# A change to a kernel

A Trainium2 kernel in raw Bass. Each change is traced through the code before it is run; then its result is given, and at the end why.

## The inputs

From the reference program:

~~~python
D_MODEL = 1024
BATCH = 1
SEQ = 512
DEPTH = 2
CTX_LEN = 256
GRID_W = 64
HEAD_DIM = 64
D_MIX = D_MODEL
GROUP_W = D_MIX // 4
Q_BLOCK = 128
ROPE_THETA = 10000.0
NORM_EPS = 1e-6
D_FF = 2816
MLA_HEADS = 4
MLA_Q_RANK = 256
MLA_KV_RANK = 128
MLA_NOPE = 64
MLA_ROPE = 32
MLA_V = 64
RWKV_HEADS = 4
RWKV_N = 64
RWKV_W_LORA = 32
RWKV_A_LORA = 32
RWKV_G_LORA = 64
RWKV_LNX_EPS = 64e-5
NA_HEADS = 4
NA_WIN_R = 8
NA_WIN_C = 16
GQA_Q_HEADS = 4
GQA_KV_HEADS = 2
MLA_COLS = MLA_Q_RANK + MLA_KV_RANK + MLA_ROPE
RWKV_COLS = 3 * GROUP_W + 2 * RWKV_W_LORA + 2 * RWKV_A_LORA + RWKV_G_LORA
NA_COLS = 3 * GROUP_W
GQA_COLS = (GQA_Q_HEADS + 2 * GQA_KV_HEADS) * HEAD_DIM
N_IN_COLS = MLA_COLS + RWKV_COLS + NA_COLS + GQA_COLS
MIX_SPLITS = [MLA_COLS, MLA_COLS + RWKV_COLS, MLA_COLS + RWKV_COLS + NA_COLS]
kernel_name = 'hybrid_parallel_group_diffusion_trunk'
~~~

The reference program's inputs, by name, type and shape:

~~~text
x: float32 [1, 512, 1024]
c: float32 [1, 1024]
ctx: float32 [1, 256, 1024]
c_ctx: float32 [1024]
w_mod: float32 [2, 1024, 9216]
b_mod: float32 [2, 9216]
norm_ffn1: float32 [2, 1024]
ffn1_w_gu: float32 [2, 1024, 5632]
ffn1_w_down: float32 [2, 2816, 1024]
norm_mix: float32 [2, 1024]
w_in: float32 [2, 1024, 2656]
w_out: float32 [2, 1024, 1024]
mla_q_norm: float32 [2, 256]
mla_kv_norm: float32 [2, 128]
mla_w_uq: float32 [2, 256, 384]
mla_w_ukv: float32 [2, 128, 512]
mla_qn: float32 [2, 96]
mla_kn: float32 [2, 96]
rwkv_shift: float32 [2, 2, 960]
rwkv_w0: float32 [2, 2, 256]
rwkv_w2: float32 [2, 2, 32, 256]
rwkv_a0: float32 [2, 2, 256]
rwkv_a2: float32 [2, 2, 32, 256]
rwkv_g2: float32 [2, 64, 256]
rwkv_k_k: float32 [2, 256]
rwkv_k_a: float32 [2, 256]
rwkv_r_k: float32 [2, 4, 64]
rwkv_lnx_g: float32 [2, 256]
rwkv_lnx_b: float32 [2, 256]
na_qn: float32 [2, 64]
na_kn: float32 [2, 64]
na_rpb: float32 [2, 4, 15, 31]
gqa_qn: float32 [2, 64]
gqa_kn: float32 [2, 64]
norm_ffn2: float32 [2, 1024]
ffn2_w_gu: float32 [2, 1024, 5632]
ffn2_w_down: float32 [2, 2816, 1024]
~~~

## The kernel

This version passes the check below. Parts that the changes do not touch are left out, as marked.

~~~python
from contextlib import ExitStack
import numpy as np
import concourse.bass as bass
from concourse import mybir
F32 = mybir.dt.float32
F32R = mybir.dt.float32r
ACT = mybir.ActivationFunctionType
ALU = mybir.AluOpType
AXX = mybir.AxisListType.X
P = 128
D_MODEL, SEQ, CTX, DEPTH, D_FF = 1024, 512, 256, 2, 2816
GRID_W, HEAD = 64, 64
KD = D_MODEL // P
NT = SEQ + CTX
LAT, CTXT = slice(0, SEQ), slice(SEQ, NT)
NF = D_FF // P
NFH = NF // 2
# ... lines 18 to 26 left out
U_QC, U_KV, U_KR, U_RW, U_WA, U_GD, U_NQ, U_NK, U_GQ, U_GK = 0, 2, 3, 4, 10, 11, 12, 14, 16, 18
U_TILES = 19
COLS = {}
# ... lines 30 to 33 left out
    COLS[_name] = (_n, _n + _w)
    _n += _w
NCOL = _n
CONSTS = ["ident", "ones", "ones64", "rot_g", "rot_m", "sel_kr", "ident2"]
class Signal:
    def __init__(self, sem, first=0):
        self.sem, self.base = sem, first
    def at(self, n):
# ... lines 42 to 48 stand in the diff
        R_N = R_H + KD * NT * 4
        R_G = R_N + 2 * KD * NT * 4
        R_W = R_G + 2 * NFH * NT * 4
        R_T = R_W + 6 * NFH * P * 4
        arena_size = nc.sbuf_usable_end - start
        ctx.enter_context(nc.sbuf_tensor("arena", [P, (arena_size - 64) // 4], F32))
        place = {"T": R_T}
        def at(name, shape, off, dt=F32):
            return nc.alloc_sbuf_tensor_at(name, shape, dt, offset=off)
        def tmp(name, shape, dt=F32):
            n = 4 * int(np.prod(shape[1:]))
            t = at(name, shape, place["T"], dt)
            place["T"] += (n + 31) // 32 * 32
            assert place["T"] <= start + arena_size, (name, place["T"])
            return t
        TOK = NT * 4
# ... lines 65 to 80 left out
        K_ = {n: const[:, i, :] for i, n in enumerate(CONSTS)}
        cols_all = tmp("cols", [P, DEPTH, NCOL])
        mod_all = tmp("mod", [P, DEPTH, 2, N_MOD])
        cols, mod = [cols_all[:, i, :] for i in range(DEPTH)], [mod_all[:, i, :, :] for i in range(DEPTH)]
        moda = tmp("moda", [P, 2, KD])
# ... lines 86 to 91 stand in the diff
        silu_g = tmp("silu_g", [P, NT])
# ... lines 93 to 101 stand in the diff
        def sem(name, first=0):
            return Signal(ctx.enter_context(nc.semaphore(name)), first)
# ... lines 104 to 108 left out
        setup_loaded = sem("setup_loaded")
        cond_step, cond_ready = sem("cond_step"), sem("cond_ready")
# ... lines 111 to 116 stand in the diff
                                                               sem("hn_hi_ready"), sem("hn_lo_ready"))
        moda_ready = sem("moda_ready")
# ... lines 119 to 124 left out
        def col(name, j=0, rows=slice(0, P)):
            a = COLS[name][0] + j
            return cols_all[rows, layer[0], a:a + 1]
# ... lines 128 to 147 left out
        def product(pe, s, kt, out, mov_hi, mov_lo, nt, tile_ready=None):
            spans = [(0, 512), (512, NT)] if nt == NT else [(0, 512)]
            for k in range(kt):
                if tile_ready is not None:
                    pe.wait_ge(tile_ready.sem, tile_ready.at(k + 1))
                for w, m in ((w_hi[s], mov_hi), (w_hi[s], mov_lo), (w_lo[s], mov_hi)):
                    for a, b in spans:
                        mm = pe.matmul(out[:, a:b], w[:, k, :], m[:, k, a:b],
# ... lines 156 to 166 stand in the diff
                dve.tensor_tensor(mod[l][:, w, j0:j1],
                                  ps[:, bank, 2 * j0:2 * j1].rearrange("p (j w) -> p w j", w=2)[:, w, :],
                                  cols[l][:, a + j0:a + j1], ALU.add).then_inc(mod_ready.sem, 1)
            n += 2
            dve.wait_ge(mod_ready.sem, mod_ready.at(n))
            for part in (2, 8):
                b0, b1 = max(j0, part * KD), min(j1, (part + 1) * KD)
                if b0 < b1:
                    v = mod[l][:, :, b0:b1]
                    dve.tensor_scalar(v, v, 0.5, None, ALU.mult).then_inc(mod_ready.sem, 1)
# ... lines 177 to 183 stand in the diff
                @block.sync
                def _(sp):
                    sp.dma_start(c_raw[:, :], A["cT"]).then_inc(setup_loaded.sem, 16)
                    sp.dma_start(cols_all[:, :, :], A["cols"]).then_inc(setup_loaded.sem, 16)
                    for i, (a, b) in enumerate(FIRST_LOADS):
                        sp.dma_start(w_mod_first[:, a:b, :],
                                     A["wmod"][0, a:b].rearrange("j p n -> p j n")).then_inc(mod_loaded[i].sem, 16)
                    sp.wait_ge(setup_loaded.sem, 80)
                @block.gpsimd
                def _(pool):
                    for x in lo_ready + block_done + evacuated + [silu_ready, glu_ready]:
                        pool.sem_inc(x.sem, 1)
                    pool.sem_inc(mod_used.sem, MOD_SLOTS)
                    pool.wait_ge(setup_loaded.sem, 80)
                    pool.tensor_tensor(sum_sq[:, :], h[:, 0, :], h[:, 0, :], ALU.mult).then_inc(sq_summed.sem, 1)
                    for k in range(1, KD):
                        pool.tensor_tensor(h_sq[:, :], h[:, k, :], h[:, k, :], ALU.mult).then_inc(h_squared.sem, 1)
                        pool.wait_ge(h_squared.sem, k)
                        pool.wait_ge(sq_summed.sem, k)
                        pool.tensor_tensor(sum_sq[:, :], sum_sq[:, :], h_sq[:, :], ALU.add).then_inc(sq_summed.sem, 1)
                        if k < KD - 1:
                            pool.wait_ge(sq_summed.sem, k + 1)
                @block.scalar
                def _(act):
                    act.dma_start(h[:, :, :], A["xT"]).then_inc(setup_loaded.sem, 16)
                    act.dma_start(const[:, :, :], A["consts"]).then_inc(setup_loaded.sem, 16)
                    act.dma_start(small[:, :], A["small"]).then_inc(setup_loaded.sem, 16)
                    act.wait_ge(setup_loaded.sem, 80)
                    act.activation(cond[:, 0, :], c_raw[:, :], ACT.Tanh, scale=0.5).then_inc(cond_step.sem, 1)
                @block.vector
                def _(dve):
                    dve.wait_ge(cond_step.sem, 1)
                    dve.scalar_tensor_tensor(out=cond[:, 1, :], in0=cond[:, 0, :], scalar=1.0, in1=c_raw[:, :],
# ... lines 217 to 233 stand in the diff
            for i in range(MOD_SLOTS):
                mod_loaded[i].phase_end(16)
        def norm_act(act, nt, between):
# ... lines 237 to 243 left out
            for k in range(KD):
                act.wait_ge(moded_ready.sem, moded_ready.at(k + 1))
                act.activation(hn_hi[:, k, 0:nt], moded[:, k % 2, 0:nt], ACT.Copy).then_inc(hn_hi_ready.sem, 1)
# ... lines 247 to 257 left out
        def square_residual(pool, s, tile, n, summed, first=False):
# ... lines 259 to 276 left out
        def norm_dve(dve, nt, gain, part, between):
# ... lines 278 to 285 left out
            def lo(k):
# ... lines 287 to 316 left out
        def ffn(l, which, nt, mod_plan=None, more=True):
            part = 0 if which == 0 else 6
            gain = "n1" if which == 0 else "n2"
            PER_HALF = NFH + KD // 2
# ... lines 321 to 326 stand in the diff
                uses.append([n + NFH * (i < steps[hf]) + (i < extra[hf]) for i, n in enumerate(uses[-1])])
            def mod_load(sp, slot, column, done):
                sp.wait_ge(mod_used.sem, done)
                sp.dma_start(w_mod[slot][:, :], A["wmod"][ml, column]).then_inc(mod_loaded[slot].sem, 16)
            with nc.Block() as block:
# ... lines 332 to 348 left out
                def _(pool):
                    norm_pool(pool, nt)
                    if more:
                        square_residuals(pool, KD // 2)
                @block.scalar
                def _(act):
                    norm_act(act, nt, lambda: [split_hi(act, s, KD, 0) for s in range(2)])
                    def gate_up(i, half, last):
                        b0 = half * PER_HALF
                        nk = NFH if last else KD
                        split_hi(act, 0, nk, i + (b0 + 1))
                        act.wait_ge(silu_ready.sem, i + silu_ready.at(half * NFH))
                        act.activation(tanh_g[:, 0:nt], ps_slot[0][:, 0:nt], ACT.Tanh,
                                       scale=0.5).then_inc(tanh_ready.sem, 1)
                        split_hi(act, 1, nk, i + (b0 + 1))
                        act.wait_ge(glu_ready.sem, i + glu_ready.at(half * NFH + 1))
                        act.activation(g_hi[:, bass.ds(i, 1), 0:nt].rearrange("p a t -> p (a t)"), glu[:, 0:nt],
                                       ACT.Copy).then_inc(g_hi_ready.sem, 1)
# ... lines 367 to 381 left out
                def _(dve):
                    norm_dve(dve, nt, gain, part, lambda: [split_lo(dve, s, KD, 0) for s in range(2)])
# ... lines 384 to 389 stand in the diff
                                                 in1=ps_slot[0][:, 0:nt], op0=ALU.add,
                                                 op1=ALU.mult).then_inc(silu_ready.sem, 1)
                        split_lo(dve, 1, nk, i + (b0 + 1))
                        dve.wait_ge(silu_ready.sem, i + silu_ready.at(half * NFH + 1))
# ... lines 394 to 396 left out
                        dve.wait_ge(g_hi_ready.sem, i + g_hi_ready.at(half * NFH + 1))
# ... lines 398 to 403 stand in the diff
                            if not last:
                                split_lo(dve, s, NFH, i + (done + 1))
                            elif half == 0:
                                split_lo(dve, s, KD, PER_HALF)
                            add_residual(dve, s, i * 2 + s, nt, part + 2, i + block_done[s].at(done + 1))
                    for half in range(2):
                        with dve.Fori(0, NFH - 1) as i:
# ... lines 411 to 417 stand in the diff
                        down(KD // 2 - 1, half, True)
# ... lines 419 to 428 stand in the diff
                        product(pe, 0, KD, ps_slot[0], hn_hi, hn_lo, nt, hn_lo_ready if first else None)
# ... lines 430 to 437 stand in the diff
                            for s in range(2):
# ... lines 439 to 453 stand in the diff
                                pe.wait_ge(lo_ready[s].sem, i + lo_ready[s].at(b0 + NFH + 1))
                                pe.wait_ge(evacuated[s].sem, i + evacuated[s].at(half * KD // 2))
                                product(pe, s, NFH, ps_slot[s], g_hi, g_lo, nt)
            norm_end()
            stream_end(2 * PER_HALF)
            for x in (tanh_ready, silu_ready, glu_ready, g_hi_ready, g_lo_ready):
                x.phase_end(NF)
            for s in range(2):
                evacuated[s].phase_end(KD)
# ... lines 463 to 468 stand in the diff
        def in_proj(l):
# ... lines 470 to 473 left out
                def _(sp):
                    with sp.Fori(0, pairs) as i:
                        for s in range(2):
                            load_block(sp, s, A["win"][l, i * 2 + s], KD, i)
                @block.gpsimd
                def _(pool):
                    norm_pool(pool, NT)
# ... lines 481 to 503 left out
                def _(dve):
                    norm_dve(dve, NT, "nm", 3, lambda: [split_lo(dve, s, KD, 0) for s in range(2)])
                    with dve.Fori(1, pairs) as i:
                        for s in range(2):
                            split_lo(dve, s, KD, i)
# ... lines 509 to 543 left out
                def _(sp):
                    with sp.Fori(0, pairs) as i:
                        for s in range(2):
                            load_block(sp, s, A["wout"][l, i * 2 + s], KD, i)
                @block.gpsimd
                def _(pool):
                    square_residuals(pool, 0)
                @block.scalar
                def _(act):
                    with act.Fori(0, pairs) as i:
                        for s in range(2):
                            split_hi(act, s, KD, i)
                @block.vector
                def _(dve):
                    for s in range(2):
                        split_lo(dve, s, KD, 0)
                    def step(i, last):
                        for s in range(2):
                            if not last:
                                split_lo(dve, s, KD, i + 1)
                            add_residual(dve, s, i * 2 + s, nt, 5, i + block_done[s].at(1))
                    with dve.Fori(0, pairs - 1) as i:
                        step(i, False)
                    step(pairs - 1, True)
                @block.tensor
                def _(pe):
                    with pe.Fori(0, pairs) as i:
                        for s in range(2):
                            pe.wait_ge(lo_ready[s].sem, i + lo_ready[s].at(1))
                            pe.wait_ge(evacuated[s].sem, i + evacuated[s].at(0))
                            product(pe, s, KD, ps_slot[s], hn_hi, hn_lo, nt)
# ... lines 575 to 594 left out
        mix_loaded = sem("mix_loaded")
        hsq_ready, hms_ready, hln_done, hrstd_ready, hnorm_ready = (sem("hsq_ready"), sem("hms_ready"), sem("hln_done"),
                                                                    sem("hrstd_ready"), sem("hnorm_ready"))
        rot_ready, rot_c_ready, rot_s_ready, roped = sem("rot_ready"), sem("rot_c_ready"), sem("rot_s_ready"), sem("roped")
        proj_ready, proj_copied = sem("proj_ready"), sem("proj_copied")
        def head_norms():
# ... lines 601 to 611 left out
            first = len(out)
# ... lines 613 to 617 left out
        def qkv(l):
            units, first = head_norms()
            groups = (range(0, first), range(first, len(units)))
            roped_units = [n for n, x in enumerate(units) if x[6] is not None]
# ... lines 622 to 628 stand in the diff
                    sp.dma_start(w_mla[:, :], A["mla"][l]).then_inc(mix_loaded.sem, 16)
                    sp.dma_start(rope[:, :, :], A["rope"]).then_inc(mix_loaded.sem, 16)
                    sp.dma_start(bias[:, :, :], A["bias"][l]).then_inc(mix_loaded.sem, 16)
                    sp.wait_ge(mix_loaded.sem, mix_loaded.at(48))
                @block.scalar
                def _(act):
# ... lines 635 to 654 left out
                    for gi, g in enumerate(groups):
# ... lines 656 to 658 left out
                                rstd_of(n - 1)
                        rstd_of(g[-1])
# ... lines 661 to 666 stand in the diff
                                else:
                                    act.activation(v_mla[:, 3 * (m - 8):3 * (m - 7), :].rearrange("p a b -> p (a b)"),
                                                   ps_proj, ACT.Copy).then_inc(proj_copied.sem, 1)
                            act.wait_ge(proj_copied.sem, proj_copied.at(N_PROJ))
                @block.tensor
                def _(pe):
# ... lines 673 to 684 left out
                    def rotate(n):
# ... lines 686 to 690 left out
                        if r >= 2:
                            pe.wait_ge(rot_s_ready.sem, rot_s_ready.at(r - 1))
                        pe.matmul(ps[0:rows.stop, 4 + r % 2, :], rotm, tiles[0][:, LAT], start=True,
                                  stop=True).then_inc(rot_ready.sem, 1)
                    def projections():
                        pe.wait_ge(mix_loaded.sem, mix_loaded.at(48))
# ... lines 697 to 704 stand in the diff
                                    out = ps_proj[0:MLA_D, a:e]
                                    if m < 4:
# ... lines 707 to 720 left out
                    for gi, g in enumerate(groups):
                        for n in g:
                            sums(n)
                            if n > g[0]:
                                rotate(n - 1)
# ... lines 726 to 731 stand in the diff
                    for n in roped_units:
                        r = rope_no[n]
                        tiles, rows, tab = units[n][0], units[n][1], units[n][6]
                        pool.wait_ge(hnorm_ready.sem, hnorm_ready.at(n + 1))
                        if r >= 2:
                            pool.wait_ge(roped.sem, roped.at(r - 1))
                        pool.tensor_tensor(rot_c[rows, r % 2, :], tiles[0][:, LAT], rope[rows, tab, :],
                                           ALU.mult).then_inc(rot_c_ready.sem, 1)
                @block.vector
                def _(dve):
                    dve.wait_ge(mix_loaded.sem, mix_loaded.at(48))
# ... lines 743 to 749 left out
                    def apply_rope(n):
# ... lines 751 to 761 left out
                        dve.tensor_tensor(tiles[0][:, LAT], rot_c[rows, r % 2, :], rot_s[rows, :],
                                          ALU.add).then_inc(roped.sem, 1)
# ... lines 764 to 770 left out
            for x, n in ((mix_loaded, 48), (hsq_ready, sq_no[NU]), (hms_ready, sq_no[NU]), (hln_done, NU),
                         (hrstd_ready, NU), (hnorm_ready, NU), (rot_ready, NR), (rot_c_ready, NR), (rot_s_ready, NR),
                         (roped, NR), (proj_ready, N_PROJ), (proj_copied, N_PROJ)):
                x.phase_end(n)
        scores_ready, biased, max_ready, exp_ready = sem("scores_ready"), sem("scores_biased"), sem("max_ready"), sem("exp_ready")
# ... lines 776 to 781 stand in the diff
            N = len(units)
            ps_s = [psf[:, 0:NT], psf[:, 1024:1024 + NT]]
            ps_t = psf[:, 2048:2048 + NT]
# ... lines 785 to 808 left out
            with nc.Block() as block:
# ... lines 810 to 857 left out
                def _(act):
                    for n in range(N + 3):
# ... lines 860 to 867 left out
                        if 1 <= n <= N:
# ... lines 869 to 873 left out
                            act.activation(probs_t[:, m % 2, k0:NT], ps_t[:, k0:NT], ACT.Copy).then_inc(probs_t_ready.sem, 1)
                        if group_end(n - 3):
                            m = n - 3
                            t, qt = MIX_TILE[units[m][0]], units[m][1]
                            act.wait_ge(o_turned.sem, o_turned.at(m // 4 + 1))
# ... lines 879 to 886 stand in the diff
                            k0, _ = keys(n)
                            dve.wait_ge(scores_ready.sem, scores_ready.at(n + 1))
                            if has_bias(n):
                                b0 = (7 - 2 * qt - 1) * GRID_W
                                dve.tensor_tensor(ps_s[n % 2][:, LAT], ps_s[n % 2][:, LAT], bias[:, hd, b0:b0 + SEQ],
                                                  ALU.add).then_inc(biased.sem, 1)
# ... lines 893 to 909 left out
                        if group_end(n - 3):
                            m = n - 3
                            t, qt = MIX_TILE[units[m][0]], units[m][1]
                            dve.wait_ge(mix_hi_ready.sem, mix_hi_ready.at(m // 4 + 1))
                            dve.tensor_tensor(hn_lo[:, t:t + 2, qt * P:(qt + 1) * P],
                                              ps[:, 6 + m % 2, P:3 * P].rearrange("p (a b) -> p a b", b=P),
                                              hn_hi[:, t:t + 2, qt * P:(qt + 1) * P].bitcast(F32),
# ... lines 917 to 923 stand in the diff
        masks = tmp("masks", [P, 2, N_MASK, P])
        scan_ones = tmp("scan_ones", [P, NT])
        kk_n = tmp("kk_n", [P, 2, NT])
        lora = tmp("lora", [P, 512])
        decay_diag = tmp("decay_diag", [P, NCH, CH])
# ... lines 929 to 935 stand in the diff
        xt_inv = at("xt_inv", [P, UNITS, P], R_G + 2 * TOK)
        ar = at("ar", [P, NTT, 2, P], R_G + 12 * TOK)
# ... lines 938 to 950 left out
        v_rw = at("v_rw", [P, NTT, P], R_W + 10 * TOK)
        y_sum = [at(f"y_sum{i}", [P, NT], R_N + (2 + i) * TOK) for i in range(2)]
# ... lines 953 to 960 stand in the diff
        wkv_scores, wkv_masked = sem("wkv_scores"), sem("wkv_masked")
# ... lines 962 to 968 left out
        def rwkv(l, nt):
            ROUNDS = [(hp, d) for hp in range(2) for d in range(2)]
            SEGS = (LAT, CTXT)
            K_OF, R_OF, V_OF = U_RW + 2, U_RW, U_RW + 4
            slots = [psf[:, i * 1024:i * 1024 + NT] for i in range(4)]
# ... lines 974 to 981 left out
            with nc.Block() as block:
                @block.sync
                def _(sp):
                    sp.dma_start(lora[:, :], A["lora"][l]).then_inc(mix_loaded.sem, 16)
                    sp.dma_start(scan_ones[:, :], A["scan"]).then_inc(mix_loaded.sem, 16)
                    sp.dma_start(masks[:, :, :, :], A["masks"]).then_inc(mix_loaded.sem, 16)
                    sp.wait_ge(mix_loaded.sem, mix_loaded.at(48))
                @block.scalar
                def _(act):
                    own = [0]
                    def link(ins):
# ... lines 993 to 1002 stand in the diff
                    for hp in range(2):
                        act.wait_ge(kk_raw.sem, kk_raw.at(hp + 1))
# ... lines 1005 to 1010 left out
                    for r, (hp, d) in enumerate(ROUNDS):
# ... lines 1012 to 1025 left out
                        for i in range(4):
                            act.wait_ge(nat_turned.sem, nat_turned.at(4 * r + i + 1))
                            src = slots[2 + i % 2]
                            if i == 0:
                                dst = a_mv[:, :, 0:64]
                                src = src.rearrange("p (a b) -> p a b", b=64)
# ... lines 1032 to 1056 left out
                def _(pe):
# ... lines 1058 to 1065 left out
                    for r, (hp, d) in enumerate(ROUNDS):
# ... lines 1067 to 1075 left out
                        for i in range(4):
                            if i >= 2:
                                pe.wait_ge(nat_copied.sem, nat_copied.at(4 * r + i - 1))
                            for tt in range(NTT):
                                t = slice(tt * P, (tt + 1) * P)
                                src = (ar[:, tt, 0, :], bk_end[:, 0, t], bk_end[:, 1, t], u[:, V_OF + hp, t])[i]
# ... lines 1082 to 1187 left out
                def _(dve):
                    own = [0]
                    def link(ins):
# ... lines 1191 to 1222 stand in the diff
                    dve.wait_ge(tanh_done.sem, tanh_done.at(1))
                    dve.tensor_scalar(u[0:64, U_GD, :], u[0:64, U_GD, :], 0.5, 0.5, ALU.mult,
                                      ALU.add).then_inc(tanh_done.sem, 1)
# ... lines 1226 to 1228 left out
                    dve.wait_ge(mix_loaded.sem, mix_loaded.at(48))
# ... lines 1230 to 1323 left out
                    for hp in range(2):
# ... lines 1325 to 1327 left out
                        dve.scalar_tensor_tensor(out=f[0][:, :], in0=slots[0], scalar=-1.0 / HEAD, in1=y_sum[hp][:, :],
                                                 op0=ALU.mult, op1=ALU.add).then_inc(fin_v.sem, 1)
# ... lines 1330 to 1338 left out
                        dve.tensor_tensor(f[0][:, :], f[0][:, :], slots[3], ALU.mult).then_inc(fin_v.sem, 1)
                        dve.wait_ge(fin_a.sem, fin_a.at(3 * hp + 3))
                        dve.tensor_tensor(hn_lo[:, 2 + hp, 0:nt], f[0][:, 0:nt], hn_hi[:, 2 + hp, 0:nt].bitcast(F32),
# ... lines 1342 to 1348 stand in the diff
                         (lx_masked, 4 * GROUPS * (LEVELS - 1)), (step_ready, 4 * GROUPS * (LEVELS - 1)),
                         (x_ready, 4 * GROUPS * LEVELS), (mv_ready, 4), (mv_copied, 4), (w_ready, 4), (w_copied, 4),
# ... lines 1351 to 1354 left out
        own_v = [0]
        def store():
            with nc.Block() as block:
                @block.sync
                def _(sp):
                    sp.dma_start(A["yT"], h[:, :, LAT]).then_inc(stored.sem, 16)
                    sp.wait_ge(stored.sem, 16)
        setup()
        for l in range(DEPTH):
# ... lines 1364 to 1403 stand in the diff
    w = w.reshape(w.shape[:-2] + (r // P, P, c // P, P))
# ... lines 1405 to 1418 left out
    A = {}
# ... lines 1420 to 1467 left out
def constants():
# ... lines 1469 to 1471 left out
    def rot(widths, offset=0):
        R = np.zeros((P, P))
        at = offset
        for w in widths:
            hf = w // 2
# ... lines 1477 to 1487 left out
    A = {"consts": np.ascontiguousarray(np.stack([mats[n] for n in CONSTS], 1))}
# ... lines 1489 to 1493 left out
    def table(axes):
        c, s = [], []
        for axis, w in axes:
            hf = w // 2
# ... lines 1498 to 1514 left out
        before = (i[:, None] < i[None, :]) if d == 0 else (i[:, None] > i[None, :])
# ... lines 1516 to 1530 left out
    A = {n: nc.dram_tensor(n, a.shape, mybir.dt.from_np(a.dtype), kind="ExternalInput").ap()
         for n, a in arrays.items()}
# ... lines 1533 to 1537 left out
~~~

## The check

Each version is built for the chip and then run in the instruction-level simulator with its race detector on. The run must end, and the outputs must be finite and agree with the reference within bounds. A version can fail by a data race, a semaphore race, a deadlock, NaN or inf, wrong values, a read of memory that it has not written, or a refusal by the build. The simulator fills memory that was never written with NaN and refuses most reads of bytes that still belong to an earlier tile.

## Change 1, to the kernel above

~~~diff
--- before.py
+++ after.py
@@ -42,7 +42,7 @@
         return self.base + n
     def phase_end(self, n):
         self.base += n
-def build_trunk(nc, A, stop=None):
+def build_trunk(nc, A):
     with ExitStack() as ctx:
         start = (nc.sbuf_base + 63) // 64 * 64
         R_H = start
@@ -86,6 +86,7 @@
         small = tmp("small", [P, 16])
         c_raw = tmp("c_raw", [P, KD * 2])
         cond = tmp("cond", [P, 3, KD * 2])
+        keep = tmp("keep", [P, KD])
         T0 = place["T"]
         sum_sq = tmp("sum_sq", [P, NT])
         tanh_g = tmp("tanh_g", [P, NT])
@@ -93,9 +94,12 @@
         glu = tmp("glu", [P, NT])
         h_sq = tmp("h_sq", [P, NT])
         MOD_SLOTS = 3
+        mod_row = at("mod_row", [2, MOD_SLOTS * P], place["T"])
+        place["T"] += 4 * MOD_SLOTS * P
         w_mod = [tmp(f"w_mod{i}", [P, D_MODEL]) for i in range(MOD_SLOTS)]
-        MOD_FIRST = 17
+        MOD_FIRST = 16
         w_mod_first = at("w_mod_first", [P, MOD_FIRST, D_MODEL], R_N)
+        mod_row_first = at("mod_row_first", [2, MOD_FIRST * P], R_T - MOD_FIRST * P * 4)
         ps = ctx.enter_context(nc.psum_tensor("ps", [P, 8, 512], F32))
         psf = ps[:, :, :].rearrange("p a b -> p (a b)")
         ps_slot = [psf[:, 0:NT], psf[:, 1024:1024 + NT]]
@@ -111,6 +115,8 @@
         mod_ready = sem("mod_ready")
         mod_loaded = [sem(f"w_mod_loaded{i}") for i in range(MOD_SLOTS)]
         mod_used = sem("w_mod_used", MOD_SLOTS)
+        mod_first_ready = sem("mod_first_rows_ready")
+        mod_copied, mod_turned = sem("mod_rows_copied"), sem("mod_rows_turned")
         sq_summed, h_squared = sem("h_sq_summed"), sem("h_squared")
         ms_ready, rstd_ready, ln_done = sem("ms_ready"), sem("rstd_ready"), sem("ln_done")
         scaled_ready, moded_ready, hn_hi_ready, hn_lo_ready = (sem("scaled_ready"), sem("moded_ready"),
@@ -156,11 +162,22 @@
                                        start=(k == 0 and w is w_hi[s] and m is mov_hi),
                                        stop=(k == kt - 1 and w is w_lo[s]))
             mm.then_inc(block_done[s].sem, 1)
-        def mod_product(pe, w, bank, j):
-            for k in range(KD):
-                mm = pe.matmul(ps[:, bank, bass.ds(j * 2, 2)], w[:, k * P:(k + 1) * P],
-                               cond[:, 2, 2 * k:2 * k + 2], start=(k == 0), stop=(k == KD - 1))
-            mm.then_inc(mod_used.sem, 1)
+        def mod_rows(pe, slots, use):
+            for m in range(slots):
+                pe.wait_ge(mod_loaded[m].sem, use(m) * 16 + mod_loaded[m].at(16))
+                for k in range(KD):
+                    mm = pe.matmul(ps[0:2, 4, m * P:(m + 1) * P], cond[:, 2, 2 * k:2 * k + 2],
+                                   w_mod[m][:, k * P:(k + 1) * P], start=(k == 0), stop=(k == KD - 1))
+                mm.then_inc(mod_used.sem, 1)
+        def mod_turn(pe, slots, bank, column, copied):
+            pe.wait_ge(mod_copied.sem, copied)
+            for m in range(slots):
+                mm = pe.matmul(ps[:, bank, bass.ds((column + m) * 2, 2)], mod_row[0:2, m * P:(m + 1) * P],
+                               K_["ident"][0:2, 0:2], start=True, stop=True)
+            mm.then_inc(mod_turned.sem, 1)
+        def mod_copy(dve, slots, ready):
+            dve.wait_ge(mod_used.sem, ready)
+            dve.tensor_copy(mod_row[:, 0:slots * P], ps[0:2, 4, 0:slots * P]).then_inc(mod_copied.sem, 1)
         def mod_finish(dve, l, bank, j0, j1, n):
             a = COLS["bmod"][0]
             for w in range(2):
@@ -177,7 +194,8 @@
                     n += 1
             dve.wait_ge(mod_ready.sem, mod_ready.at(n))
             return n
-        FIRST_LOADS = ((0, 6), (6, 12), (12, MOD_FIRST))
+        FIRST_GROUP = 4
+        FIRST_LOADS = ((0, 4), (4, 8), (8, MOD_FIRST))
         def setup():
             n_setup = [0]
             with nc.Block() as block:
@@ -217,17 +235,32 @@
                                              op0=ALU.add, op1=ALU.mult).then_inc(cond_ready.sem, 1)
                     dve.wait_ge(cond_ready.sem, 1)
                     dve.tensor_scalar(cond[:, 2, :], cond[:, 1, :], 0.5, None, ALU.mult).then_inc(cond_ready.sem, 1)
-                    dve.wait_ge(mod_used.sem, mod_used.at(MOD_FIRST))
+                    for g in range(MOD_FIRST // FIRST_GROUP):
+                        dve.wait_ge(mod_first_ready.sem, g + 1)
+                        dve.tensor_copy(mod_row_first[:, g * 512:(g + 1) * 512], ps[0:2, g, :]).then_inc(mod_copied.sem, 1)
+                    dve.wait_ge(mod_turned.sem, MOD_FIRST // FIRST_GROUP)
                     n_setup[0] = mod_finish(dve, 0, 5, 0, MOD_FIRST, 0)
                 @block.tensor
                 def _(pe):
                     pe.wait_ge(cond_ready.sem, 2)
                     for i, (a, b) in enumerate(FIRST_LOADS):
                         pe.wait_ge(mod_loaded[i].sem, 16)
-                        for j in range(a, b):
-                            mod_product(pe, w_mod_first[:, j, :], 5, j)
+                        for j in range(a, b, FIRST_GROUP):
+                            for k in range(KD):
+                                mm = pe.matmul(ps[0:2, j // FIRST_GROUP, :], cond[:, 2, 2 * k:2 * k + 2],
+                                               w_mod_first[:, j:j + FIRST_GROUP, k * P:(k + 1) * P],
+                                               start=(k == 0), stop=(k == KD - 1))
+                            mm.then_inc(mod_first_ready.sem, 1)
+                    for j in range(MOD_FIRST):
+                        if j % FIRST_GROUP == 0:
+                            pe.wait_ge(mod_copied.sem, j // FIRST_GROUP + 1)
+                        mm = pe.matmul(ps[:, 5, 2 * j:2 * j + 2], mod_row_first[0:2, j * P:(j + 1) * P],
+                                       K_["ident"][0:2, 0:2], start=True, stop=True)
+                        if j % FIRST_GROUP == FIRST_GROUP - 1:
+                            mm.then_inc(mod_turned.sem, 1)
             setup_loaded.phase_end(80)
-            mod_used.phase_end(MOD_FIRST)
+            mod_copied.phase_end(MOD_FIRST // FIRST_GROUP)
+            mod_turned.phase_end(MOD_FIRST // FIRST_GROUP)
             mod_ready.phase_end(n_setup[0])
             h_squared.phase_end(KD - 1)
             sq_summed.phase_end(KD)
@@ -321,6 +354,9 @@
             ml, mj0, steps, extra = mod_plan or (0, 0, (0, 0), (0, 0))
             mod_from = [mj0, mj0 + NFH * steps[0] + extra[0]]
             mod_upto = [mod_from[1], mod_from[1] + NFH * steps[1] + extra[1]]
+            turns = [0]
+            for hf in range(2):
+                turns.append(turns[-1] + (NFH if steps[hf] else 0) + (1 if extra[hf] else 0))
             n_mod = [0]
             uses = [[0] * MOD_SLOTS]
             for hf in range(2):
@@ -384,6 +420,7 @@
                     def gate_up(i, half, last):
                         b0 = half * PER_HALF
                         nk = NFH if last else KD
+                        r = steps[half]
                         split_lo(dve, 0, nk, i + (b0 + 1))
                         dve.wait_ge(tanh_ready.sem, i + tanh_ready.at(half * NFH + 1))
                         dve.scalar_tensor_tensor(out=silu_g[:, 0:nt], in0=tanh_g[:, 0:nt], scalar=1.0,
@@ -398,6 +435,8 @@
                         dve.tensor_tensor(g_lo[:, bass.ds(i, 1), 0:nt].rearrange("p a t -> p (a t)"), glu[:, 0:nt],
                                           g_hi[:, bass.ds(i, 1), 0:nt].rearrange("p a t -> p (a t)").bitcast(F32),
                                           ALU.subtract).then_inc(g_lo_ready.sem, 1)
+                        if r:
+                            mod_copy(dve, r, i * r + mod_used.at(mod_from[half] - mj0 + r))
                     def down(i, half, last):
                         done = half * PER_HALF + NFH
                         for s in range(2):
@@ -411,7 +450,9 @@
                             gate_up(i, half, False)
                         gate_up(NFH - 1, half, True)
                         if mod_upto[half] > mod_from[half]:
-                            dve.wait_ge(mod_used.sem, mod_used.at(mod_upto[half] - mj0))
+                            if extra[half]:
+                                mod_copy(dve, extra[half], mod_used.at(mod_upto[half] - mj0))
+                            dve.wait_ge(mod_turned.sem, mod_turned.at(turns[half + 1]))
                             n_mod[0] = mod_finish(dve, ml, 6 + half, mod_from[half], mod_upto[half], n_mod[0])
                         with dve.Fori(0, KD // 2 - 1) as i:
                             down(i, half, False)
@@ -419,10 +460,7 @@
                 @block.tensor
                 def _(pe):
                     norm_pe(pe, nt)
-                    def mod_step(i, half, slot, column, use):
-                        pe.wait_ge(mod_loaded[slot].sem, use * 16 + mod_loaded[slot].at(16))
-                        mod_product(pe, w_mod[slot], 6 + half, column)
-                    def gate_up(i, half, first=False):
+                    def gate_up(i, half, first=False, is_first=False):
                         b0 = half * PER_HALF
                         pe.wait_ge(lo_ready[0].sem, i + lo_ready[0].at(b0 + 1))
                         pe.wait_ge(silu_ready.sem, i + silu_ready.at(half * NFH))
@@ -430,8 +468,12 @@
                         pe.wait_ge(lo_ready[1].sem, i + lo_ready[1].at(b0 + 1))
                         pe.wait_ge(glu_ready.sem, i + glu_ready.at(half * NFH))
                         product(pe, 1, KD, ps_slot[1], hn_hi, hn_lo, nt)
-                        for m in range(steps[half]):
-                            mod_step(i, half, m, i * steps[half] + (mod_from[half] + m), i + uses[half][m])
+                        r = steps[half]
+                        if r:
+                            if not is_first:
+                                mod_turn(pe, r, 6 + half, i * r + (mod_from[half] - r),
+                                         i + mod_copied.at(turns[half]))
+                            mod_rows(pe, r, lambda m: i + uses[half][m])
                     for half in range(2):
                         b0 = half * PER_HALF
                         if half == 1:
@@ -439,15 +481,16 @@
                                 pe.wait_ge(evacuated[s].sem, evacuated[s].at(KD // 2))
                         if half == 0:
                             pe.wait_ge(rstd_ready.sem, rstd_ready.at(1))
-                            gate_up(0, 0, first=True)
-                            with pe.Fori(1, NFH) as i:
-                                gate_up(i, half)
-                        else:
-                            with pe.Fori(0, NFH) as i:
-                                gate_up(i, half)
-                        for m in range(extra[half]):
-                            mod_step(NFH, half, m, mod_from[half] + NFH * steps[half] + m,
-                                     uses[half][m] + NFH * (m < steps[half]))
+                        gate_up(0, half, first=(half == 0), is_first=True)
+                        with pe.Fori(1, NFH) as i:
+                            gate_up(i, half)
+                        if steps[half]:
+                            mod_turn(pe, steps[half], 6 + half, mod_from[half] + (NFH - 1) * steps[half],
+                                     mod_copied.at(turns[half] + NFH))
+                        if extra[half]:
+                            mod_rows(pe, extra[half], lambda m: uses[half][m] + NFH * (m < steps[half]))
+                            mod_turn(pe, extra[half], 6 + half, mod_from[half] + NFH * steps[half],
+                                     mod_copied.at(turns[half + 1]))
                         pe.wait_ge(g_lo_ready.sem, g_lo_ready.at((half + 1) * NFH))
                         with pe.Fori(0, KD // 2) as i:
                             for s in range(2):
@@ -463,6 +506,8 @@
             if more:
                 squares_end()
             mod_used.phase_end(mod_upto[1] - mj0)
+            mod_copied.phase_end(turns[2])
+            mod_turned.phase_end(turns[2])
             mod_ready.phase_end(n_mod[0])
             for i in range(MOD_SLOTS):
                 mod_loaded[i].phase_end(16 * uses[-1][i])
@@ -622,7 +667,8 @@
             rope_no = {n: r for r, n in enumerate(roped_units)}
             sq_no = [sum(len(x[0]) for x in units[:n]) for n in range(len(units) + 1)]
             N_PROJ = 10
-            ps_proj = psf[:, 3072:3072 + NT]
+            ps_projs = [psf[:, 3072:3072 + NT], psf[:, 2048:2048 + NT]]
+            group0_ropes = sum(n < first for n in roped_units)
             with nc.Block() as block:
                 @block.sync
                 def _(sp):
@@ -661,6 +707,7 @@
                         if gi == 0:
                             for m in range(N_PROJ):
                                 act.wait_ge(proj_ready.sem, proj_ready.at(m + 1))
+                                ps_proj = ps_projs[m % 2]
                                 if m < 8:
                                     dst = (q_mla[m] if m < 4 else k_mla[m - 4])[0:MLA_D, :]
                                     act.activation(dst, ps_proj[0:MLA_D, :], ACT.Copy).then_inc(proj_copied.sem, 1)
@@ -697,8 +744,11 @@
                         pe.wait_ge(hnorm_ready.sem, hnorm_ready.at(2))
                         W4 = 4 * MLA_D
                         for m in range(N_PROJ):
-                            if m >= 1:
-                                pe.wait_ge(proj_copied.sem, proj_copied.at(m))
+                            ps_proj = ps_projs[m % 2]
+                            if m >= 2:
+                                pe.wait_ge(proj_copied.sem, proj_copied.at(m - 1))
+                            elif m == 1:
+                                pe.wait_ge(rot_s_ready.sem, rot_s_ready.at(group0_ropes))
                             if m < 8:
                                 hd = m % 4
                                 for a, e in ((0, 512), (512, NT)):
@@ -726,6 +776,7 @@
                         rotate(g[-1])
                         if gi == 0:
                             projections()
+                            pe.wait_ge(proj_copied.sem, proj_copied.at(N_PROJ))
                 @block.gpsimd
                 def _(pool):
                     pool.wait_ge(mix_loaded.sem, mix_loaded.at(48))
@@ -776,6 +827,9 @@
         probs_turned, probs_t_ready, pv_ready = sem("probs_turned"), sem("probs_t_ready"), sem("pv_ready")
         sum_inverted, o_ready = sem("sum_inverted"), sem("o_ready")
         o_turned, mix_hi_ready, mix_lo_ready = sem("o_turned"), sem("mix_hi_ready"), sem("mix_lo_ready")
+        keep_ready, shift_step = sem("keep_ready"), sem("shift_step")
+        shift_prev, shift_next = [at(n, [P, NT], R_N + (2 + i) * TOK) for i, n in enumerate(("shift_prev", "shift_next"))]
+        SHIFTED = U_NQ - U_RW
         MIX_TILE = {"mla": 0, "na": 4, "gqa": 6}
         def attention(l, nt):
             units = [(m, qt, hd) for m in ("mla", "na", "gqa") for qt in range(nt // P) for hd in range(4)]
@@ -879,8 +933,33 @@
                             act.activation(hn_hi[:, t:t + 2, qt * P:(qt + 1) * P],
                                            ps[:, 6 + m % 2, P:3 * P].rearrange("p (a b) -> p a b", b=P),
                                            ACT.Copy).then_inc(mix_hi_ready.sem, 1)
+                @block.gpsimd
+                def _(pool):
+                    pool.wait_ge(keep_ready.sem, keep_ready.at(2))
+                    own = 0
+                    for n in range(SHIFTED):
+                        t = u[:, U_RW + n, :]
+                        wide = lambda c: c.broadcast_to([P, NT])
+                        pool.tensor_tensor(shift_prev[:, :], t, wide(col("mu0", n)), ALU.mult)
+                        pool.tensor_tensor(shift_next[:, :], t, wide(col("mu1", n)),
+                                           ALU.mult).then_inc(shift_step.sem, 1)
+                        pool.wait_ge(shift_step.sem, shift_step.at(own + 1))
+                        pool.tensor_tensor(t, t, wide(keep[:, n:n + 1]), ALU.mult).then_inc(shift_step.sem, 1)
+                        for i, (src, to, back) in enumerate(((shift_prev, 1, 0), (shift_next, 0, 1))):
+                            pool.wait_ge(shift_step.sem, shift_step.at(own + 2 + i))
+                            for x in (LAT, CTXT):
+                                o = t[:, x.start + to:x.stop - back]
+                                mm = pool.tensor_tensor(o, o, src[:, x.start + back:x.stop - to], ALU.add)
+                            mm.then_inc(shift_step.sem, 1)
+                        own += 4
+                        pool.wait_ge(shift_step.sem, shift_step.at(own))
                 @block.vector
                 def _(dve):
+                    a, b = COLS["mu0"]
+                    a1, b1 = COLS["mu1"]
+                    dve.tensor_tensor(keep[:, :], cols[l][:, a:b], cols[l][:, a1:b1], ALU.add).then_inc(keep_ready.sem, 1)
+                    dve.wait_ge(keep_ready.sem, keep_ready.at(1))
+                    dve.tensor_scalar(keep[:, :], keep[:, :], -1.0, 1.0, ALU.mult, ALU.add).then_inc(keep_ready.sem, 1)
                     for n in range(N + 3):
                         if n < N:
                             m, qt, hd = units[n]
@@ -917,7 +996,7 @@
                                               ALU.subtract).then_inc(mix_lo_ready.sem, 1)
             for x, n in ((scores_ready, N), (biased, biases[N]), (max_ready, N), (exp_ready, N), (probs_turned, N),
                          (probs_t_ready, N), (pv_ready, N), (sum_inverted, N), (o_ready, N), (o_turned, N // 4),
-                         (mix_hi_ready, N // 4), (mix_lo_ready, N // 4)):
+                         (mix_hi_ready, N // 4), (mix_lo_ready, N // 4), (keep_ready, 2), (shift_step, 4 * SHIFTED)):
                 x.phase_end(n)
         place["T"] = T0
         N_MASK = 11
@@ -929,7 +1008,6 @@
         state = tmp("state", [P, 2, CH])
         chunk_decay = tmp("chunk_decay", [P, NCH])
         half_bias = tmp("half_bias", [P, 8])
-        keep = tmp("keep", [P, 8])
         ka_rest = tmp("ka_rest", [P, 2])
         UNITS = 2 * NTT
         x_inv = at("x_inv", [P, UNITS, P], R_G)
@@ -953,8 +1031,7 @@
         kd_sum = [at(f"kd_sum{i}", [P, NT], R_N + (KD + 2 + i) * TOK) for i in range(2)]
         v_step = sem("vector_step")
         a_step = sem("scalar_step")
-        shifted, shift_copied, tanh_done, kk_raw, kk_ready = (sem("shifted"), sem("shift_copied"), sem("tanh_done"),
-                                                              sem("kk_raw"), sem("kk_ready"))
+        tanh_done, kk_raw = sem("tanh_done"), sem("kk_raw")
         sums_ready, rsq_ready = sem("head_sums_ready"), sem("head_rsqrt_ready")
         lora_ready, gate_tanh, exps_in, exps_out = sem("lora_ready"), sem("gate_tanh"), sem("exp_args"), sem("exp_done")
         features, nat_turned, nat_copied = sem("features"), sem("nat_turned"), sem("nat_copied")
@@ -993,10 +1070,6 @@
                         own[0] += 1
                         ins.then_inc(a_step.sem, 1)
                         act.wait_ge(a_step.sem, a_step.at(own[0]))
-                    for n in range(8):
-                        act.wait_ge(shifted.sem, shifted.at(n + 1))
-                        act.activation(u[:, U_RW + n, :], f[n % 2][:, :], ACT.Copy).then_inc(shift_copied.sem, 1)
-                    act.wait_ge(shift_copied.sem, shift_copied.at(8))
                     link(act.activation(u[0:64, U_WA, :], u[0:64, U_WA, :], ACT.Tanh))
                     act.activation(u[0:64, U_GD, :], u[0:64, U_GD, :], ACT.Tanh, scale=0.5).then_inc(tanh_done.sem, 1)
                     act.preload_act_table_set("natural_log_exp_and_others")
@@ -1191,32 +1264,10 @@
                         own[0] += 1
                         ins.then_inc(v_step.sem, 1)
                         dve.wait_ge(v_step.sem, v_step.at(own[0]))
-                    a, b = COLS["mu0"]
-                    a1, b1 = COLS["mu1"]
-                    link(dve.tensor_tensor(keep[:, :], cols[l][:, a:b], cols[l][:, a1:b1], ALU.add))
-                    link(dve.tensor_scalar(keep[:, :], keep[:, :], -1.0, 1.0, ALU.mult, ALU.add))
                     a, b = COLS["w0"][0], COLS["a0"][1]
                     link(dve.tensor_scalar(half_bias[:, :], cols[l][:, a:b], 0.5, None, ALU.mult))
                     a, b = COLS["ka"]
                     link(dve.tensor_scalar(ka_rest[:, :], cols[l][:, a:b], -1.0, 1.0, ALU.mult, ALU.add))
-                    for n in range(8):
-                        t, o = u[:, U_RW + n, :], f[n % 2]
-                        if n >= 2:
-                            dve.wait_ge(shift_copied.sem, shift_copied.at(n - 1))
-                        link(dve.tensor_scalar(o[:, :], t, keep[:, n:n + 1], None, ALU.mult))
-                        for s in SEGS:
-                            x = slice(s.start + 1, s.stop)
-                            y = slice(s.start, s.stop - 1)
-                            mm = dve.scalar_tensor_tensor(out=o[:, x], in0=t[:, y], scalar=col("mu0", n), in1=o[:, x],
-                                                          op0=ALU.mult, op1=ALU.add)
-                        link(mm)
-                        for s in SEGS:
-                            x = slice(s.start + 1, s.stop)
-                            y = slice(s.start, s.stop - 1)
-                            mm = dve.scalar_tensor_tensor(out=o[:, y], in0=t[:, x], scalar=col("mu1", n), in1=o[:, y],
-                                                          op0=ALU.mult, op1=ALU.add)
-                        mm.then_inc(shifted.sem, 1)
-                    dve.wait_ge(shift_copied.sem, shift_copied.at(8))
                     for hp in range(2):
                         dve.tensor_scalar(kk_n[:, hp, :], u[:, K_OF + hp, :], col("kk", hp), None,
                                           ALU.mult).then_inc(kk_raw.sem, 1)
@@ -1342,7 +1393,7 @@
                                           ALU.subtract).then_inc(fin_v.sem, 1)
                     own_v[0] = own[0]
             LINKS_A = 1 + 2 + 2
-            for x, n in ((mix_loaded, 48), (a_step, LINKS_A), (v_step, own_v[0]), (shifted, 8), (shift_copied, 8),
+            for x, n in ((mix_loaded, 48), (a_step, LINKS_A), (v_step, own_v[0]),
                          (tanh_done, 2), (kk_raw, 2), (rsq_ready, 4), (sums_ready, 2), (lora_ready, 8), (gate_tanh, 8),
                          (exps_in, 4), (exps_out, 20), (features, 4), (nat_turned, 16), (nat_copied, 16),
                          (wkv_scores, 4 * UNITS), (wkv_masked, 4 * UNITS), (lx_ready, 4 * GROUPS * LEVELS),
@@ -1364,40 +1415,13 @@
             last = l == DEPTH - 1
             layer[0] = l
             first = l == 0
-            ffn(l, 0, NT, (0, MOD_FIRST, (3, 2), (0, 0)) if first else None)
-            if stop == "ffn":
-                break
+            ffn(l, 0, NT, (0, MOD_FIRST, (3, 2), (1, 0)) if first else None)
             in_proj(l)
-            if stop == "in":
-                break
             qkv(l)
-            if stop == "qkv":
-                break
             attention(l, SEQ if last else NT)
-            if stop == "attn":
-                break
             rwkv(l, SEQ if last else NT)
-            if stop == "rwkv":
-                break
             out_proj(l, SEQ if last else NT)
             ffn(l, 1, SEQ if last else NT, None if last else (l + 1, 0, (3, 3), (3, 3)), more=not last)
-        dbg = [n for n in A if n.startswith("dbg_")]
-        if dbg:
-            loc = locals()
-            with nc.Block() as block:
-                @block.sync
-                def _(sp):
-                    for n in dbg:
-                        t = loc[n[4:]]
-                        v = t[tuple(slice(0, x) for x in t.shape)]
-                        v = v.bitcast(F32) if n.endswith(("hi", "lo")) else v
-                        if stop == "attn" and n[4:6] == "hn":
-                            sp.dma_start(A[n][:, 0:2], v[:, 0:2]).then_inc(setup_loaded.sem, 16)
-                            v = v[:, 4:8]
-                            sp.dma_start(A[n][:, 4:8], v).then_inc(setup_loaded.sem, 16)
-                            continue
-                        sp.dma_start(A[n], v).then_inc(setup_loaded.sem, 16)
-                    sp.wait_ge(setup_loaded.sem, setup_loaded.at(16 * (len(dbg) + (sum("hn" in d for d in dbg) if stop == "attn" else 0))))
         store()
 def tiles_of(w, rows=P):
     r, c = w.shape[-2:]
~~~

### Trace

1. Hunks in order.
 - `build_trunk` loses `stop`.
 - `keep` [P,8] moves ahead of `T0`.
 - `mod_row` [2,384] is new, `MOD_FIRST` goes 17→16, and `mod_row_first` [2,2048] sits at `R_T - 8192`.
 - New semaphores are `mod_first_ready`, `mod_copied` and `mod_turned`, and before `attention` `keep_ready` and `shift_step`.
 - `mod_product` becomes `mod_rows` (bank 4), `mod_copy` and `mod_turn` (banks 6/7).
 - `setup` uses banks 0-3 for rows and bank 5 for turned columns.
 - `ffn` gets `turns`, a DVE copy per gate step, and reordered PE turns.
 - `qkv` has two projection buffers (banks 6-7 and 4-5).
 - `attention` gets a Pool token shift using `shift_prev`/`shift_next` at R_N+2 and +3 TOK.
 - `rwkv` loses its shift, and the driver's plan becomes `(0, 16, (3,2), (1,0))`.

2. Space. TOK=3072. The regions before R_T hold 24576+49152+67584+33792 = 175104 bytes. Of about 212992 usable, 37888 remain, less the start offset and padding. The visible tmps are const 3584, mod 1152, moda/small/c_raw 64 each, cond 192, keep 32, five NT rows 15360, mod_row 1536 and w_mod 12288, together 34336. `cols` adds 8·NCOL; NCOL is not printed, and 200 columns would give 1600, total 35936. This fits unless omitted lines hold more than about 1.9 KiB. In the rwkv area `keep` merely moves.

3. Overlays in setup. `w_mod_first` now covers R_N to R_N+65536, which ends 16384 bytes into R_G. `mod_row_first` occupies the last 8 KiB of R_W, starting at R_N+142336. They are disjoint, and the FFN's weight loads come in a later Block.

4. Setup arithmetic. `FIRST_LOADS` (0,4),(4,8),(8,16) gives groups j=0; 4; 8,12, written to `ps[0:2, j // FIRST_GROUP, :]`, banks 0..3. The moving operand is 4×128 = 512 columns, one bank, and the stationary one is [128,2]. Is the 3-D moving view against a 2-D output accepted? Element counts agree at 512 and engine access patterns carry several free dims; the builder's own shape test is not visible. Row w, column j·128+p is sum w[k,p]·cond[k,w], the old product transposed. The turn has lhsT [2,128] against a 2×2 identity, giving [128,2] at columns 2j. That is the layout `mod_finish` reads.

5. Setup ordering. `ident` is loaded under `setup_loaded` 80. ScalarE waits for 80 before `cond_step`, DVE follows, and PE waits `cond_ready` 2, so the identity has landed. `mod_first_ready` reaches 1..4 and DVE waits g+1, so it reads bank g after PE has left it. PE waits `mod_copied` 1..4 before the turns at j=0,4,8,12. `mod_turned` rises at j=3,7,11,15, to 4, and DVE waits for 4 before bank 5. Each turn starts its own group; the Trainium skill says on its PSUM page that `first_mm` clears bits, not data, so earlier columns stay readable. Both `phase_end` values are 4. `mod_used` is no longer raised by setup's matmuls and its phase_end left with them.

6. Coverage of modulation columns. Setup finishes 0..15. Half 0 starts at 16 with 33 steps plus 1 extra, reaching 50; half 1 adds 22, reaching 72. The first norm needs parts 0 and 1, columns 0..15. Part 2 begins at 16 and is first needed by `add_residual(... part + 2 ...)` in half 0's `down`, after `mod_finish` covers 16..49. `for part in (2, 8)` halves columns 16..23 there in one call.

7. Gate loop counts, half 0 with r=3. At PE i=0 there is no turn and rows are written to bank 4; `mod_used` reaches at(3). DVE's i=0 wait is 0·3+at(0+3), and the copy makes `mod_copied` at(1). At PE i=1 the wait is 1+at(0), the turn goes to column 3+16-3 = 16, and then bank 4 is rewritten. At i=5 the column is 28 and the wait at(5). After the loop the column is 16+30 = 46 and the wait at(11). The extra row makes `mod_used` at(34); DVE waits `mod_upto - mj0` = 34, copies, and PE waits at(12), turning column 49. `turns` is [0,12,23], and half 1 has 11 turns without an extra. DVE's waits at(12) and at(23) match.

8. Bank 4 and `mod_row` hazards. PE rewrites bank 4 only after waiting for the previous copy. DVE rewrites `mod_row` only after step i's rows complete, and PE issues those behind the previous turn. The Trainium skill says on its TensorE page that MATMULs complete in program order, so that turn has read its operand. Does the norm use bank 4? Its lines are omitted, but `pe.wait_ge(rstd_ready.sem, rstd_ready.at(1))` stands before the first gate step.

9. Cycle check. DVE's copy at i waits for PE rows i, and PE rows i wait for DVE's copy i-1 and the loads. PE's next products wait for lo/silu/glu values that DVE produces earlier in step i. The dependence always points backwards, so no cycle appears.

10. Weight slot reuse. Uses are [12,11,11] after half 0, so slot 0 takes the extra and then half 1's first column. The load must come after the 34th use. The SP expressions are among omitted lines; `mod_load(sp, slot, column, done)` gets `done` from there. A credit formula fixed at steps=2 could be one use short, and this cannot be tested on the page. It remains the open item.

11. Projections. At m=0 banks 6-7 are used. At m=1 banks 4-5, shared with rotations, follow `rot_s_ready.at(group0_ropes)`, so DVE's reads of those banks are done. At m=2 PE waits `proj_copied` 1, and at m=9 it waits 8, so buffer 1's last tenant (m=7) is copied. ScalarE picks the same `m % 2`. PE then waits for 10 before group 1 rotates into banks 4-5. Could m=1 wait for a DVE rope scheduled after group 1? PE and ScalarE iterate group by group with a tail for `g[-1]`; DVE's loop is omitted, so that part stays unverified.

12. Pool shift. SHIFTED = 12-4 = 8, equal to `keep`'s width and u tiles 4..11. First trip: `shift_prev` has no increment, `shift_next` makes 1, the keep multiply 2, the prev adds 3, the next adds 4; waits are own+1, own+2, own+3, own+4. Is the unsignalled `shift_prev` complete before use? The Trainium skill states on its GPSIMD page that each core handles its own 16 partitions and completion needs all cores; each core's queue is FIFO, so the later instruction's signal covers the earlier. The trailing LAT/CTXT pair is covered likewise. Last trip starts at own=28, and phase_end is 32.

13. Shift values. Prev: o = [start+1, stop) takes src [start, stop-1). Next: o = [start, stop-1) takes src [start+1, stop). Segment ends match the removed code, and t was multiplied into both sources before being scaled. All operands are SBUF F32, with a step-0 column as second input of the multiplies. DVE writes `keep` twice, signalling 2, before Pool reads.

14. Shift buffers. R_N+2 and +3 TOK are mix tiles 2 and 3. Attention's printed writes go to t, t+1 for t=0,4,6, and `y_sum` takes those bytes only in the later rwkv Block. Omitted attention buffers are not visible there.

15. Removed rwkv waits. ScalarE's wait on `shifted` used to order DVE's `half_bias` before ScalarE. Is that order lost? `act.wait_ge(kk_raw.sem, kk_raw.at(hp + 1))` remains, and DVE raises `kk_raw` after both links, so a bias read beyond that wait is ordered. The tanh on `U_WA` reads tiles finished in the previous Block. `LINKS_A` needs no change, since the removed ScalarE copies were not `link`ed.

16. Weighing. No printed line leads to a fault. The riskiest new access is PE rewriting bank 4 each gate step, closed by `pe.wait_ge(mod_copied.sem, copied)`. What remains is the slot wait for the single extra and DVE's rope order, both in omitted lines. The forecast is a pass.

Verdict before the run: it passes the check (chance of passing: 73 in 100).

### Result

The version passed the check.

## Why change 1 passed

A near version failed with a semaphore race:

~~~text
SemaphoreRace: DVE (I-215) waits for semaphore $117 w_mod_used >= 7, which can be met by Pool (I-164) (incremented it to 3), PE (I-238) (incremented it to 7) and also by PE (I-238) (incremented it to 7), PE (I-247) (incremented it to 11): on hardware the wait may pass after either.
~~~

From that version to this one (the hunks that bear on the fault; 2 others are left out):

~~~diff
--- before.py
+++ after.py
@@ -116,4 +116,5 @@
         mod_loaded = [sem(f"w_mod_loaded{i}") for i in range(MOD_SLOTS)]
         mod_used = sem("w_mod_used", MOD_SLOTS)
+        mod_first_ready = sem("mod_first_rows_ready")
         mod_copied, mod_turned = sem("mod_rows_copied"), sem("mod_rows_turned")
         sq_summed, h_squared = sem("h_sq_summed"), sem("h_squared")
@@ -236,5 +237,5 @@
                     dve.tensor_scalar(cond[:, 2, :], cond[:, 1, :], 0.5, None, ALU.mult).then_inc(cond_ready.sem, 1)
                     for g in range(MOD_FIRST // FIRST_GROUP):
-                        dve.wait_ge(mod_used.sem, mod_used.at((g + 1) * FIRST_GROUP))
+                        dve.wait_ge(mod_first_ready.sem, g + 1)
                         dve.tensor_copy(mod_row_first[:, g * 512:(g + 1) * 512], ps[0:2, g, :]).then_inc(mod_copied.sem, 1)
                     dve.wait_ge(mod_turned.sem, MOD_FIRST // FIRST_GROUP)
@@ -250,5 +251,5 @@
                                                w_mod_first[:, j:j + FIRST_GROUP, k * P:(k + 1) * P],
                                                start=(k == 0), stop=(k == KD - 1))
-                            mm.then_inc(mod_used.sem, FIRST_GROUP)
+                            mm.then_inc(mod_first_ready.sem, 1)
                     for j in range(MOD_FIRST):
                         if j % FIRST_GROUP == 0:
@@ -259,5 +260,4 @@
                             mm.then_inc(mod_turned.sem, 1)
             setup_loaded.phase_end(80)
-            mod_used.phase_end(MOD_FIRST)
             mod_copied.phase_end(MOD_FIRST // FIRST_GROUP)
             mod_turned.phase_end(MOD_FIRST // FIRST_GROUP)
~~~

The easiest place to break was setup's new handshake between TensorE's row products and DVE's row copies. The near version counted on `mod_used`, which Pool also raises in the same Block with `pool.sem_inc(mod_used.sem, MOD_SLOTS)`, an increment of 3 that nothing orders against PE's. Its DVE wait for the first group is `mod_used.at((g + 1) * FIRST_GROUP)`, that is 3+4 = 7. Pool's 3 with one PE increment of 4 meets it. If Pool is late, one PE increment gives only 4 and two give 8. The message names these alternatives: Pool's I-164 with PE's I-238, or PE's I-238 with I-247 and no Pool; the values 7 and 11 that it prints include Pool's 3.

The rule comes from the message: a wait must not be one that an increment it does not count can help to meet, unless that increment is ordered after the wait or after the increments that the wait counts. The passing version waits `mod_first_ready.sem, g + 1`, and only PE raises that semaphore, by 1 per group in program order.

The kernel before the change was protected because `mod_used.at(MOD_FIRST)` was 3+17 = 20, the full total, so every increment was needed. Later, `mod_used` is waited on in the ffn Blocks, after setup's Block has ended; dropping `mod_used.phase_end(MOD_FIRST)` keeps its base at 3, matching Pool's increment alone.

On a chip. No chip run of this version is shown, and a pass in the simulator leaves that open.

The trace in hindsight. The forecast was right. Step 5 decided it: it read `mod_first_ready` reaching 1..4 and noted that `mod_used` is no longer raised by setup's matmuls. It did not say why a separate semaphore is needed: Pool's unordered 3 on `mod_used`. Step 16 instead ranked bank 4 as the riskiest access.

The pass settles, for the simulator, the open doubts of step 2 (size of `cols`), step 4 (the 3-D moving operand), step 10 (slot credit), step 11 (rope order) and step 14 (attention's unseen buffers). Steps 2, 10, 11 and 14 rested on left-out lines, and step 4 on the builder's shape test, which is not shown; step 10's fixed credit formula was a guess.

To carry over. When a change turns one wait for a semaphore's full total into several waits on partial counts, check whether another engine in the same Block also increments that semaphore without order, as Pool's initial credit does here.
